# A change to a kernel

A Trainium2 kernel in raw Bass. Each change is traced through the code before it is run; then its result is given, and at the end why.

## The inputs

From the reference program:

~~~python
D_MODEL = 1024
BATCH = 1
SEQ = 1024
DEPTH = 1
DEC_BATCH = 8
DEC_SEQ = 16
PAST_LEN = 128
CHUNK = 64
Q_BLOCK = 128
HEAD_DIM = 64
SB_HEADS = 8
FOX_HEADS = 8
SB_WIDTH = SB_HEADS * HEAD_DIM
FOX_WIDTH = FOX_HEADS * HEAD_DIM
IN_WIDTH = 3 * SB_WIDTH + 3 * FOX_WIDTH + FOX_HEADS
N_GROUPS = 4
EXPERTS_PER_GROUP = 4
N_EXPERTS = N_GROUPS * EXPERTS_PER_GROUP
TOP_K = 2
EXPERT_HIDDEN = 256
N_MOD = 6
RMS_EPS = 1e-6
kernel_name = 'stickbreak_fox_hmoe_stream_step'
_drawn_inputs = setup_inputs
def setup_inputs(seed: int = 0) -> dict:
    key = jax.random.key(seed)
    ks = jax.random.split(key, 32)
    f32 = jnp.float32
    def nrm(k, shape, scale):
        return jax.random.normal(k, shape, f32) * scale
    d = D_MODEL
    return {
        'x_prompt': nrm(ks[0], (BATCH, SEQ, d), 1.0),
        'x_sample': nrm(ks[1], (DEC_BATCH, DEC_SEQ, d), 1.0),
        'cache_sb_k': nrm(ks[2], (DEPTH, DEC_BATCH, SB_HEADS, PAST_LEN, HEAD_DIM), 1.0),
        'cache_sb_v': nrm(ks[3], (DEPTH, DEC_BATCH, SB_HEADS, PAST_LEN, HEAD_DIM), 1.0),
        'cache_fox_k': nrm(ks[4], (DEPTH, DEC_BATCH, FOX_HEADS, PAST_LEN, HEAD_DIM), 1.0),
        'cache_fox_v': nrm(ks[5], (DEPTH, DEC_BATCH, FOX_HEADS, PAST_LEN, HEAD_DIM), 1.0),
        'cache_fox_logf': jax.nn.log_sigmoid(2.0 + nrm(ks[6], (DEPTH, DEC_BATCH, FOX_HEADS, PAST_LEN), 1.0)),
        'c_prompt': nrm(ks[7], (BATCH, d), 1.0),
        'c_sample': nrm(ks[8], (DEC_BATCH, d), 1.0),
        'w_ada': nrm(ks[9], (DEPTH, d, N_MOD * d), d ** -0.5),
        'b_ada': nrm(ks[10], (DEPTH, N_MOD * d), 0.01),
        'g_mix': 1.0 + nrm(ks[11], (DEPTH, d), 0.02),
        'w_in': nrm(ks[12], (DEPTH, d, IN_WIDTH), d ** -0.5),
        'b_f': 2.0 + nrm(ks[13], (DEPTH, FOX_HEADS), 0.1),
        'w_ba': nrm(ks[14], (DEPTH, SB_WIDTH, d), SB_WIDTH ** -0.5),
        'w_bb': nrm(ks[15], (DEPTH, FOX_WIDTH, d), FOX_WIDTH ** -0.5),
        'w_gate': nrm(ks[16], (DEPTH, d, 2 * d), d ** -0.5),
        'b_gate': nrm(ks[17], (DEPTH, 2 * d), 0.01),
        'w_out': nrm(ks[18], (DEPTH, d, d), d ** -0.5),
        'g_moe': 1.0 + nrm(ks[19], (DEPTH, d), 0.02),
        'w_rg': nrm(ks[20], (DEPTH, d, N_GROUPS), d ** -0.5),
        'b_rg': nrm(ks[21], (DEPTH, N_GROUPS), 0.01),
        'w_re': nrm(ks[22], (DEPTH, d, N_EXPERTS), d ** -0.5),
        'b_re': nrm(ks[23], (DEPTH, N_EXPERTS), 0.01),
        'w1': nrm(ks[24], (DEPTH, N_EXPERTS, d, EXPERT_HIDDEN), d ** -0.5),
        'w3': nrm(ks[25], (DEPTH, N_EXPERTS, d, EXPERT_HIDDEN), d ** -0.5),
        'w2': nrm(ks[26], (DEPTH, N_EXPERTS, EXPERT_HIDDEN, d), EXPERT_HIDDEN ** -0.5),
        'g_final': 1.0 + nrm(ks[27], (d,), 0.02),
    }
def setup_inputs(seed=0):
    import zlib
    import numpy as np
    out = dict(_drawn_inputs(seed))
    spreads = {}
    factors = {'b_gate': 22.662,
     'b_rg': 55.438,
     'b_re': 60.634,
     'g_final': 30.141,
     'g_mix': 2.779,
     'cache_fox_logf': 2.843,
     'g_moe': 3.749}
    for name, (base, spread) in spreads.items():
        noise = np.random.default_rng([zlib.crc32(name.encode()), seed]).standard_normal(out[name].shape)
        drawn = base * np.exp(spread * noise) if base else spread * noise
        out[name] = __import__('jax').numpy.asarray(drawn.astype(out[name].dtype))
    for name, factor in factors.items():
        out[name] = (out[name] * factor).astype(out[name].dtype)
    return out
~~~

## The kernel

This version passes the check below. Parts that the changes do not touch are left out, as marked.

~~~python
import concourse.bass as bass
from concourse import mybir
from contextlib import ExitStack
F32 = mybir.dt.float32
F32R = mybir.dt.float32r
BF16 = mybir.dt.bfloat16
I32 = mybir.dt.int32
ACT = mybir.ActivationFunctionType
ALU = mybir.AluOpType
AX = mybir.AxisListType.X
P = 128
D = 1024
KD = D // P
SEQ = 1024
NB, NQ, PAST = 8, 16, 128
T = SEQ + NB * NQ
TT = T // P
CH = 384
NC = T // CH
HD, H = 64, 8
PAIRS = H // 2
PASTS = NB * PAST
SB_Q, SB_K, SB_V = 0, 512, 1024
FX_Q, FX_K, FX_V, FX_F = 1536, 2048, 2560, 3072
NG, EG, NE, EH = 4, 4, 16, 256
SLOT_TILES = 33
MASKED = -1.0e30
EARLY = 1
LO = 32
EPS = 1e-6
class Count:
    def __init__(self, sem, base=0):
        self.sem, self.base, self.n = sem, base, 0
    def inc(self, ins):
        ins.then_inc(self.sem, 1)
        self.n += 1
        return self.value()
    def value(self):
        return self.base + self.n
    def then_wait(self, eng, ins):
        eng.wait_ge(self.sem, self.inc(ins))
def program(nc, x_prompt, x_sample, cache_sb_k, cache_sb_v, cache_fox_k, cache_fox_v, cache_fox_logf,
# ... lines 43 to 45 left out
    scratch = lambda name, shape, dt=F32: nc.dram_tensor(name, shape, dt, kind="Internal").ap()
    ada_d = scratch("ada_d", (6, NB + 1, D))
# ... lines 48 to 61 left out
        def sem(name):
            taken.append(nc.alloc_semaphore(f"{stage}_{name}"))
            return taken[-1]
# ... lines 65 to 68 left out
    with top:
        sb, sem = holder(top, "all")
# ... lines 71 to 75 left out
        cT = slots[:, 0:KD * (NB + 1)].rearrange("p (k n) -> p k n", n=NB + 1)
        G = top.enter_context(nc.psum_tensor("G", [P, 6, 512], F32))
        TB = top.enter_context(nc.psum_tensor("TB", [P, 2, 512], F32))
        def stage_pre(hhi, hlo, wvhi, wvlo, z):
            ctx = ExitStack()
            with ctx:
                sb, sem = holder(ctx, "pre")
                NR = NB + 1
# ... lines 84 to 315 left out
                def _(dve):
# ... lines 317 to 350 left out
                    def low_v(c):
                        dve.wait_ge(v_hi, c + 1)
                        dve.tensor_tensor(wvlo[:, 2 * c:2 * c + 2, :], raw[at_v[c] % RING][:], wvhi[:, 2 * c:2 * c + 2, :].bitcast(F32), ALU.subtract).then_inc(v_lo, 1)
# ... lines 354 to 374 left out
                    for n in range(1, NQT):
# ... lines 376 to 378 left out
                        low(2 * n)
# ... lines 380 to 386 stand in the diff
                right = lambda name, shape, dt=F32: ctx.enter_context(nc.sbuf_tensor(f"proj_{name}", shape, dt, side="right"))
                wraw = [right(f"wraw{j}", [P, KD, P]) for j in range(3)]
                whi = [right(f"whi{j}", [P, KD, P], F32R) for j in range(2)]
                wlo = [right(f"wlo{j}", [P, KD, P], F32R) for j in range(2)]
                cache = [right(f"cache{j}", [P, NB, P]) for j in range(2)]
                past = [right("past0", [P, PASTS]), sb("past1", [P, PASTS])]
                qrow = [right(f"qrow{j}", [P, T]) for j in range(2)]
                full = [sb(f"full{j}", [P, T]) for j in range(2)]
                tok = [sb(f"tok{j}", [P, 3 * 512]) for j in range(2)]
# ... lines 396 to 406 stand in the diff
                k_out = [sem(f"k_out{j}") for j in range(2)]
                t_out = [sem(f"t_out{j}") for j in range(2)]
# ... lines 409 to 427 stand in the diff
                def add(step, chunk):
                    splits[step].append(len(chunks))
                    chunks.append(chunk)
                def add_col(step, u):
                    kind = units[u]
                    if kind[0] == "g":
                        src, m = wg_v[:, :, kind[1] * P:(kind[1] + 1) * P], len(ring)
                    else:
                        col = {("q", 0): SB_Q, ("k", 0): SB_K, ("q", 1): FX_Q, ("k", 1): FX_K}[kind[0:2]] + kind[2] * P
                        src, m = w_v[:, :, col:col + P], len(ring)
                    last_use = max([v for v in ring if ring[v] == m % 2], default=None)
                    ring[u] = m % 2
# ... lines 440 to 446 stand in the diff
                        if u == FIRST_COL + 4:
                            for v in range(u, u + 3):
                                need[v] = len(chunks)
# ... lines 450 to 465 stand in the diff
                def banks(u):
# ... lines 467 to 471 left out
                def _(sp):
                    def load(c):
                        if c >= 3:
                            sp.wait_ge(w_lo, c - 2)
# ... lines 476 to 487 left out
                    def store_f():
                        sp.wait_ge(logf_ready, 1)
                        sp.dma_start(lf_p[0, 0], z[:, 0:SEQ]).then_inc(lf_out, 16)
                        sp.dma_start(lf_s[0].rearrange("b h i -> h b i"), z[:, SEQ:T].rearrange("h (b i) -> h b i", i=NQ)).then_inc(lf_out, 16)
                        sp.wait_ge(F_ready, 1)
                        sp.dma_start(F_d, F[:]).then_inc(lf_out, 16)
                    def load_first():
# ... lines 495 to 497 left out
                        for j, row in enumerate((0, 4)):
                            sp.dma_start(first_q[:, j, :], qk_d[row]).then_inc(first_in, 16)
                    def store(u):
                        kind = units[u]
                        if kind[0] == "v":
# ... lines 503 to 505 left out
                            sp.wait_ge(ev_act, act_n[u])
                            tv = tok[j][:].rearrange("p (c n) -> p c n", n=512)
                            sp.dma_start(v_d[c * 3 * P:(c + 1) * 3 * P, f * 512:(f + 1) * 512].rearrange("(c p) n -> p c n", p=P), tv).then_inc(t_out[j], 16)
                            for i in range(3):
                                t = 3 * c + i
                                if t < TT - 1:
                                    sp.dma_start(o_p[0, 0, :, t * P:(t + 1) * P, :].rearrange("h q d -> q h d"),
                                                 tv[:, i, :].rearrange("q (h d) -> q h d", d=HD)).then_inc(t_out[j], 16)
                                else:
                                    for b in range(NB):
                                        sp.dma_start(o_s[0, b].rearrange("h q d -> q h d"),
                                                     tv[b * NQ:(b + 1) * NQ, i, :].rearrange("q (h d) -> q h d", d=HD)).then_inc(t_out[j], 16)
                        elif kind[0] == "q":
                            j = (q_n[u] - 1) % 2
                            sp.wait_ge(ev_act, act_n[u])
                            sp.dma_start(qk_d[qk_row(kind)], qrow[j][:]).then_inc(q_out[j], 16)
                        elif kind[0] == "k":
# ... lines 523 to 534 stand in the diff
                            if u == NU - 1:
                                sp.dma_start(gate_d[kind[1]], last_gate[:]).then_inc(last_out, 16)
                            else:
                                sp.dma_start(gate_d[kind[1]], full[j][:]).then_inc(g_out[j], 16)
                    def store_k(u):
                        kind = units[u]
                        f, p = kind[1:]
                        j = (t_n[u] - 1) % 2
                        o_p, o_s = (fxk_p, fxk_s) if f else (sbk_p, sbk_s)
                        kt = tok[j][:, 0:T].rearrange("p (t n) -> p t n", n=P)
                        sp.wait_ge(k_turned, k_n[u])
                        for h in range(2):
                            sp.dma_start(o_p[0, 0, 2 * p + h].rearrange("(t p) d -> p t d", p=P), kt[:, 0:TT - 1, h * HD:(h + 1) * HD]).then_inc(t_out[j], 16)
# ... lines 548 to 566 stand in the diff
                    sp.dma_start(cl.rearrange("h (b k) -> h b k", k=PAST), cache_fox_logf[0].rearrange("b h k -> h b k")).then_inc(cl_in, 16)
                    for c in range(3):
                        load(c)
                    for u in range(NU + 2):
                        if u < NU:
                            for c in range(n_split[u - 1] + 3 if u else 3, min(n_split[u] + 3, NCH)):
                                load(c)
                            if units[u][0] == "g" and g_n[u] == 1:
# ... lines 575 to 578 left out
                        if u == NU - 3:
                            load_first()
                        if 1 <= u <= NU:
# ... lines 582 to 584 left out
                                if c + 2 < 8:
                                    load_cache(c + 2)
# ... lines 587 to 602 stand in the diff
                        sp.wait_ge(t_out[j], t_before[j][-1])
                        sp.wait_ge(g_out[j], 16 * (8 if j else 7))
                @block.tensor
                def _(pe):
                    for u in range(1, NU):
                        kind = units[u]
                        g = 3 * (u % 2)
                        if need[u]:
# ... lines 611 to 620 stand in the diff
                                    t = 3 * kind[2] + i
# ... lines 622 to 631 stand in the diff
                                    for c in range(NC):
                                        m = pe.matmul(G[:, g + c, 0:CH], w[r][:, k, :], a[:, k, c * CH:(c + 1) * CH],
                                                      start=k == 0 and q == 0, stop=k == KD - 1 and q == 2)
                        m.then_inc(prod_done, 1)
                @block.scalar
                def _(act):
                    def high(c):
                        _, hi, _, last_use = chunks[c]
                        act.wait_ge(w_in_[c % 3], 16 * (c // 3 + 1))
                        if last_use is not None:
                            act.wait_ge(prod_done, last_use)
# ... lines 643 to 645 left out
                        act.activation(hi, src, ACT.Copy).then_inc(w_hi, 1)
                    for u in range(NU):
                        kind = units[u]
                        if u + 1 < NU:
                            for c in splits[u + 1]:
                                high(c)
                        if u == 0:
                            step = Count(f_act)
# ... lines 654 to 660 stand in the diff
                        if kind[0] == "v":
                            n = t_n[u] - 1
                            if n >= 2:
                                act.wait_ge(t_out[n % 2], t_before[n % 2][n])
                            act.activation(tok[n % 2][:].rearrange("p (c n) -> p c n", n=512), banks(u), ACT.Copy).then_inc(ev_act, 1)
                        elif kind[0] == "q":
# ... lines 667 to 669 left out
                            act.activation(three(qrow[n % 2]), src, ACT.Copy, scale=scale_of(kind)).then_inc(ev_act, 1)
                        elif kind[0] == "k":
# ... lines 672 to 677 left out
                            act.activation(three(full[m % 2]), src, ACT.Copy).then_inc(ev_act, 1)
                        elif kind[0] == "g":
# ... lines 680 to 686 left out
                            act.activation(three(last_gate if u == NU - 1 else full[j]), src, ACT.Sigmoid, bias=vecT[:, kind[1]:kind[1] + 1]).then_inc(ev_act, 1)
                @block.vector
                def _(dve):
                    def low(c):
                        _, hi, lo, last_use = chunks[c]
                        dve.wait_ge(w_hi, c + 1)
                        if last_use is not None:
                            dve.wait_ge(prod_done, last_use)
                        src = wraw[c % 3][:]
# ... lines 696 to 702 stand in the diff
                                x = dve.transpose(out[LO * j:LO * (j + 1), :, LO * i:LO * (i + 1)], src[LO * i:LO * (i + 1), :, LO * j:LO * (j + 1)])
                        return x
                    def forget():
                        step = Count(f_dve)
# ... lines 707 to 710 left out
                        none = lambda n: zero[:, 0:1].to_broadcast([H, n])
                        step.inc(dve.tensor_tensor_scan(F[:, 0:SEQ], z[:, 0:SEQ], none(SEQ), 0.0, ALU.add, ALU.add))
                        for b in range(NB):
                            lo, new = SEQ + b * PAST, SEQ + PASTS + b * NQ
                            step.then_wait(dve, dve.tensor_tensor_scan(F[:, lo:lo + PAST], cl[:, b * PAST:(b + 1) * PAST],
                                                                       none(PAST), 0.0, ALU.add, ALU.add))
                            step.inc(dve.tensor_tensor_scan(F[:, new:new + NQ], z[:, SEQ + b * NQ:SEQ + (b + 1) * NQ],
                                                            none(NQ), F[:, lo + PAST - 1:lo + PAST], ALU.add, ALU.add))
                        dve.wait_ge(f_dve, step.value())
# ... lines 720 to 726 stand in the diff
                        if u == 0:
                            forget()
                        if u and units[u - 1][0] == "k":
                            m, n = k_n[u - 1] - 1, t_n[u - 1] - 1
                            if n >= 2:
                                dve.wait_ge(t_out[n % 2], t_before[n % 2][n])
                            dve.wait_ge(ev_act, act_n[u - 1])
                            turn(tok[n % 2][:, 0:T].rearrange("p (t n) -> p t n", n=P), full[m % 2][:].rearrange("p (t n) -> p t n", n=P)).then_inc(k_turned, 1)
                        c = cache_at(u)
                        if c is not None:
                            dve.wait_ge(cache_in[c % 2], 32 * (c // 2 + 1))
# ... lines 738 to 757 stand in the diff
                both = range(2)
                AHEAD = 2
                WIDE = SEQ + P
                qs = [first_q[:, 0, :], first_q[:, 2, :]]
                ks = [first_q[:, 1, :], sb("ks1", [P, T])[:]]
                kc = [sb(f"kc{j}", [P, PASTS]) for j in both]
                qz = [sb(f"qz{j}", [P, NB, 2 * NQ]) for j in both]
                vt = [sb(f"vt{j}", [P, TT, P]) for j in both]
                vc = [sb(f"vc{j}", [P, NB, P]) for j in both]
                fb0 = sb("fb0", [P, 2, SEQ + 2 * P])
# ... lines 768 to 771 left out
                fb = [fb0[:], stick_rows[:, 0:2 * (SEQ + 2 * P)].rearrange("p (e n) -> p e n", e=2)]
                WT = [sb(f"WT{i}", [P, 2 * (TT - 1), P]) for i in both]
# ... lines 774 to 776 left out
                mnew = [sb(f"mnew{f}", [P, P], BF16) for f in both]
                unit = sb("unit", [P, WIDE])
# ... lines 779 to 784 stand in the diff
                f_in = [sem(f"f_in{j}") for j in both]
# ... lines 786 to 788 left out
                turned, t_taken, pv_done, y_hi, y_lo = sem("turned"), sem("t_taken"), sem("pv_done"), sem("y_hi"), sem("y_lo")
                block = ctx.enter_context(nc.Block())
                steps = [(pr, t) for pr in range(2 * PAIRS) for t in range(TT)]
# ... lines 792 to 849 left out
                def _(sp):
# ... lines 851 to 863 left out
                    def load_v(pr):
# ... lines 865 to 867 left out
                        for half in both:
                            sp.dma_start(vc[j][:, :, half * HD:(half + 1) * HD], src[:, 2 * u + half]).then_inc(v_in[j], 16)
                    def load_f(pr):
                        u, j = pr % PAIRS, pr % 2
                        for e in both:
                            h, row = 2 * u + e, fb[j][:, e, :]
                            sp.dma_start(row[:, 0:SEQ], F_d[h:h + 1, 0:SEQ].to_broadcast([P, SEQ])).then_inc(f_in[j], 16)
                            for b in range(NB):
# ... lines 876 to 882 stand in the diff
                        if pr == 0:
# ... lines 884 to 889 stand in the diff
                                sp.wait_ge(min_ready, n_fx(TT * (pr - 1)))
# ... lines 891 to 894 left out
                            load_v(pr)
# ... lines 896 to 901 stand in the diff
                    sp.wait_ge(blank_out, 16 * (TT + 1))
                @block.tensor
                def _(pe):
                    def scores(n):
                        pr, t = steps[n]
                        f, j = pr // PAIRS, pr % 2
# ... lines 908 to 930 left out
                    def past_and_new(n, at):
# ... lines 932 to 937 left out
                        for odd in both:
                            for b in range(odd, NB, 2):
                                rows = slice(b // 2 * 2 * NQ, (b // 2 + 1) * 2 * NQ)
# ... lines 941 to 959 left out
                    def values(n):
                        pr, t = steps[n]
                        j, y, w = pr % 2, y_use(n), WT[n % 2]
                        if t == 0:
# ... lines 964 to 969 stand in the diff
                                for e in both:
                                    m = pe.matmul(G[side_of[e], 4 + y % 2, (t % 4) * P:(t % 4 + 1) * P], vt[j][:, b, side_of[e]], w[:, 2 * b + e, :],
                                                  start=b == 0, stop=b == nblocks(n) - 1)
                        else:
                            for e in both:
                                pe.matmul(G[side_of[e], 4 + y % 2, 0:P], vt[j][:, TT - 1, side_of[e]], w[:, 2 + e, :], start=True, stop=False)
                            for b in range(NB):
                                new = slice(b * NQ, (b + 1) * NQ)
# ... lines 978 to 983 stand in the diff
                        if fox(i) and i < NS:
# ... lines 985 to 987 left out
                        if fox(i) and i < NS:
# ... lines 989 to 994 stand in the diff
                        lo, hi, at = parts(n)[c]
# ... lines 996 to 1051 left out
                def _(dve):
                    def stick(n):
# ... lines 1054 to 1057 left out
                        for c, (lo, hi, _) in enumerate(parts(n)):
# ... lines 1059 to 1064 left out
                            for e in both:
                                after = 0.0 if top else SC[:, e, first + hi:first + hi + 1]
                                dve.tensor_tensor_scan(SC[:, e, first + lo:first + hi][:, ::-1], R[x % 2][:, e, 0:hi - lo][:, ::-1], unmask[:, ::-1],
                                                       after, ALU.mult, ALU.add).then_inc(scanned, 1)
                        dve.wait_ge(scanned, 2 * n_parts[n + 1])
                        dve.wait_ge(s_ready, n_parts[n + 1])
                        dve.tensor_tensor(s[:, :, 0:w], s[:, :, 0:w], SC[:, :, first + 1:SEQ + 1], ALU.mult).then_inc(sb_ready, 1)
                    def least(n):
                        pr, t = steps[n]
                        w, s, at = keys(n), S[n % (AHEAD + 1)], parts(n)[0][2]
                        if t == 0:
                            dve.wait_ge(f_in[pr % 2], F_DMAS * ((pr - PAIRS) // 2 + 1))
# ... lines 1077 to 1083 left out
                    def invert(n):
# ... lines 1085 to 1088 left out
                        for e in both:
                            dve.tensor_scalar(s[:, e, 0:w], s[:, e, 0:w], ssum[:, at + e:at + e + 1], None, ALU.mult).then_inc(fox_ready, 1)
                    def low_y(n):
                        pr, t = steps[n]
                        dve.wait_ge(y_hi, y_use(n) + 1)
# ... lines 1094 to 1103 stand in the diff
                            least(i + AHEAD)
# ... lines 1105 to 1109 left out
        def stage_merge(yhi, ylo, mhi, mlo, oraw, early, q_place, owhi, owlo):
            ctx = ExitStack()
            with ctx:
# ... lines 1113 to 1124 left out
                w_hi, w_lo, prod_done, m_ready, mix_ready, mix_hi, mix_lo = (sem("mw_hi"), sem("mw_lo"), sem("prod_done"), sem("m_ready"),
# ... lines 1126 to 1128 left out
                NU = 2 * KD
# ... lines 1130 to 1297 left out
        def stage_tail(mhi, mlo, gate_w, gate_b, gate_row, raw, tile_expert, tile_side, token, dest, share, whi, wlo, staged, first):
            ctx = ExitStack()
            with ctx:
# ... lines 1301 to 1349 left out
                w_hi, w_lo, prod_done, gated, x1_ready, squared, rooted, inverted, scaled, h2_ready = (
                    sem("w_hi"), sem("w_lo"), sem("prod_done"), sem("gated"), sem("x1_ready"), sem("squared"), sem("rooted"), sem("inverted"),
# ... lines 1352 to 1367 left out
                NR = NB + 1
# ... lines 1369 to 1376 left out
                def _(sp):
# ... lines 1378 to 1406 left out
                    def load_gate():
                        sp.wait_ge(prod_done, TT)
                        wa_v = w_ada[0].rearrange("(k p) n -> p k n", p=P)
# ... lines 1410 to 1429 left out
                    expert, side = Values(sp, tile_expert, NE - 1), Values(sp, tile_side, 1, 0)
# ... lines 1431 to 1625 left out
                def _(dve):
# ... lines 1627 to 1771 left out
                    col = lambda bank, c: TB[:, bank, c * SLOT_TILES:(c + 1) * SLOT_TILES]
# ... lines 1773 to 1781 left out
        def stage_experts(tile_expert, tile_side, tok, dest, share, first, last):
            ctx = ExitStack()
            with ctx:
# ... lines 1785 to 1826 left out
                def half(b, c):
                    return b[:, c * HK:(c + 1) * HK, :]
                @block.sync
                def _(sp):
                    experts = Values(sp, tile_expert, NE - 1)
                    side = Values(sp, tile_side, 1, 0)
# ... lines 1833 to 1974 left out
                def _(act):
# ... lines 1976 to 2007 left out
                    side = Values(act, tile_side, 1, 0)
# ... lines 2009 to 2035 left out
                def _(dve):
# ... lines 2037 to 2066 left out
                    side = Values(dve, tile_side, 1, 0)
# ... lines 2068 to 2084 left out
                    def total(t):
                        if t == 0:
                            dve.wait_ge(last.g2_in, 16 * (1 + NB))
                        dve.wait_ge(y_in[t], 16)
                        dve.tensor_tensor(y[t], y[t], g2[t // (TT - 1)][:], ALU.mult).then_inc(weighed, 1)
# ... lines 2090 to 2093 left out
                    def norm(t):
# ... lines 2095 to 2099 left out
                        dve.scalar_tensor_tensor(by_half(x1[t]), summed(t), ss[:, t:t + 1], by_half(gf[:]), ALU.mult, ALU.mult).then_inc(o_ready, 1)
# ... lines 2101 to 2107 left out
        first_in, last_out = nc.alloc_semaphore("first_in"), nc.alloc_semaphore("last_out")
        with nc.sbuf_tensor("wide", [P, 2, KD, D], F32R, side="right") as wide:
# ... lines 2110 to 2124 stand in the diff
        share = slots[:, 2 * SLOT_TILES:3 * SLOT_TILES]
        with nc.sbuf_tensor("yhi", [P, KD, T], F32R, side="right") as yhi, nc.sbuf_tensor("ylo", [P, KD, T], F32R, side="right") as ylo, \
                nc.sbuf_tensor("q_place", [P, 3, T], F32, side="right") as q_place, \
                nc.sbuf_tensor("early_raw", [P, 2, 4, P], F32, side="right") as early_raw, \
# ... lines 2129 to 2135 stand in the diff
            mhi = mixed.enter_context(nc.sbuf_tensor("mixhi", [P, KD, T], F32R))
            mlo = mixed.enter_context(nc.sbuf_tensor("mixlo", [P, KD, T], F32R))
            stage_merge(yhi, ylo, mhi, mlo, oraw, early, q_place, whi, wlo)
        with nc.sbuf_tensor("plain", [P, 2, KD, D], F32, side="right") as plain:
# ... lines 2140 to 2164 left out
~~~

## The check

Each version is built for the chip and then run in the instruction-level simulator with its race detector on. The run must end, and the outputs must be finite and agree with the reference within bounds. A version can fail by a data race, a semaphore race, a deadlock, NaN or inf, wrong values, a read of memory that it has not written, or a refusal by the build. The simulator fills memory that was never written with NaN and refuses most reads of bytes that still belong to an earlier tile. The race detector takes semaphore waits and drains, with what follows from them, as order. Queue order serves between TensorE's matmuls and transposes, except in the row-tile case below; on another engine it does not order a compute instruction's write after an earlier compute instruction's read, whatever the distance. It also counts as data races, when nothing orders them, two engines on one PSUM bank and 32-partition quadrant, reads included; two matmuls from different row tiles of one tiling mode into one bank and quadrant; and two Pool instructions in which different Q7 cores both read or both write the same 16 partitions, the cores being counted from each operand's start partition. A wait on an engine's compute instruction covers its earlier compute instructions. Most reads of SBUF or PSUM bytes last written under another tensor's name are refused, padding included.

## Change 1, to the kernel above

~~~diff
--- before.py
+++ after.py
@@ -380,7 +380,7 @@
                         low(2 * n + 1)
                         if n < NQT - 1:
                             finish(n + 1)
-        def stage_project(hhi, hlo, wvhi, wvlo, z, first_q, first_in, last_gate, last_out, ada_raw):
+        def stage_project(hhi, hlo, wvhi, wvlo, z, first_q, first_in, last_gate, last_out):
             ctx = ExitStack()
             with ctx:
                 sb, sem = holder(ctx, "proj")
@@ -396,11 +396,10 @@
                 F = sb("F", [H, SEQ + PASTS + P])
                 zero = sb("zero", [H, 1])
                 e, cl = full[1][0:H, :], cache[0][0:H].rearrange("h b n -> h (b n)")
-                NR = NB + 1
                 w_in_ = [sem(f"w_in{j}") for j in range(3)]
                 cache_in = [sem(f"cache_in{j}") for j in range(2)]
                 cl_in, padded = sem("cl_in"), sem("padded")
-                w_hi, w_lo, prod_done, ev_act, ev_dve = sem("w_hi"), sem("w_lo"), sem("prod_done"), sem("ev_act"), sem("ev_dve")
+                w_hi, w_lo, prod_done, ev_act = sem("w_hi"), sem("w_lo"), sem("prod_done"), sem("ev_act")
                 k_turned, c_turned = sem("k_turned"), sem("c_turned")
                 f_act, f_dve, e_ready, logf_ready, F_ready = sem("f_act"), sem("f_dve"), sem("e_ready"), sem("logf_ready"), sem("F_ready")
                 q_out = [sem(f"q_out{j}") for j in range(2)]
@@ -409,19 +408,16 @@
                 g_out = [sem(f"g_out{j}") for j in range(2)]
                 c_out = [sem(f"c_out{j}") for j in range(2)]
                 lf_out = sem("lf_out")
-                a_in, a_out, a_w = sem("a_in"), sem("a_out"), [sem(f"a_w{j}") for j in range(2)]
-                a_step = sem("a_step")
                 block = ctx.enter_context(nc.Block())
                 w_v = w_in[0].rearrange("(k p) n -> p k n", p=P)
                 wg_v = w_gate[0].rearrange("(k p) n -> p k n", p=P)
                 qk = lambda p: [("q", 0, p), ("k", 0, p), ("q", 1, p), ("k", 1, p)]
                 units = ([("v", 0, c) for c in range(3)] + qk(0) + [("v", 1, c) for c in range(3)] +
                          qk(1) + qk(2) + qk(3) +
-                         [x for c in range(KD) for x in ((("g", 2 * c), ("g", 2 * c + 1)) + ((("a", 2 + c // 2, c % 2),) if c < 6 else ()))])
+                         [("g", c) for c in range(2 * KD)])
                 NU = len(units)
                 FIRST_COL = 3
                 chunks, splits, need, ring = [], [[] for _ in range(NU + 1)], [0] * NU, {}
-                wa_v = w_ada[0].rearrange("(k p) n -> p k n", p=P)
                 def wide_chunk(src, col, c, last_use):
                     return (src[:, 2 * c:2 * c + 2, col:col + 512], wvhi[:, 2 * c:2 * c + 2, :].rearrange("p k n -> p (k n)"),
                             wvlo[:, 2 * c:2 * c + 2, :].rearrange("p k n -> p (k n)"), last_use)
@@ -440,7 +436,7 @@
                     add(step, (src, whi[m % 2][:], wlo[m % 2][:], last_use))
                     need[u] = len(chunks)
                 for u in range(1, NU):
-                    if units[u][0] not in "va":
+                    if units[u][0] != "v":
                         add_col(u, u)
                     if FIRST_COL + 1 <= u < FIRST_COL + 5:
                         add(u, wide_chunk(w_v, FX_V, u - FIRST_COL - 1, FIRST_COL - 1))
@@ -450,16 +446,12 @@
                 NCH = len(chunks)
                 n_split = [sum(len(s) for s in splits[:u + 1]) for u in range(NU + 1)]
                 inv = lambda kinds: [sum(1 for x in units[:u + 1] if x[0] in kinds) for u in range(NU)]
-                act_n, dve_n, k_n, g_n, t_n, a_n = inv("vqkg"), inv("a"), inv("k"), inv("g"), inv("vk"), inv("a")
+                act_n, k_n, g_n, t_n = inv("vqkg"), inv("k"), inv("g"), inv("vk")
                 q_n = inv("q")
                 scale_of = lambda kind: (-1.0 if kind[1] else 1.0) * HD ** -0.5
                 qk_row = lambda kind: 8 * kind[1] + (4 if kind[0] == "k" else 0) + kind[2]
                 cache_at = lambda u: g_n[u] // 2 - 1 if units[u][0] == "g" and g_n[u] % 2 == 0 else None
                 K_UNITS = 8
-                V_DONE = FIRST_COL + 6
-                a_units = [u for u in range(NU) if units[u][0] == "a"]
-                a_bias, a_gain = tok[0][:, 0:6 * P], tok[0][:, 6 * P:8 * P]
-                a_row = lambda n: tok[1][:, n * P:(n + 1) * P]
                 V_STORES, K_STORES = lambda c: 16 * (1 + (3 if c < 2 else 2 + NB)), 16 * (2 + NB)
                 t_bytes = [V_STORES(x[2]) if x[0] == "v" else K_STORES for x in units if x[0] in "vk"]
                 t_before = [[sum(b for i, b in enumerate(t_bytes[:n]) if i % 2 == j) for n in range(len(t_bytes) + 1)] for j in range(2)]
@@ -523,12 +515,6 @@
                             j = (k_n[u] - 1) % 2
                             sp.wait_ge(ev_act, act_n[u])
                             sp.dma_start(qk_d[qk_row(kind)], full[j][:]).then_inc(k_out[j], 16)
-                        elif kind[0] == "a":
-                            _, r, half = kind
-                            sp.wait_ge(ev_dve, dve_n[u])
-                            for j in range(4):
-                                col = half * 512 + j * P
-                                sp.dma_start(ada_d[r, :, col:col + P], a_row(a_n[u] - 1)[LO * j:LO * j + NR, :]).then_inc(a_out, 16)
                         else:
                             j = g_n[u] % 2
                             sp.wait_ge(ev_act, act_n[u])
@@ -548,19 +534,6 @@
                         for b in range(NB):
                             sp.dma_start(o_s[0, b, 2 * p:2 * p + 2].rearrange("h q d -> q h d"),
                                          kt[b * NQ:(b + 1) * NQ, TT - 1, :].rearrange("q (h d) -> q h d", d=HD)).then_inc(t_out[j], 16)
-                    def load_bias():
-                        for j in range(2):
-                            sp.wait_ge(t_out[j], t_before[j][-1])
-                        b_rows = b_ada[:, 2 * D:5 * D].rearrange("a (u j i) -> a j u i", j=4, i=P)
-                        g_rows = g_moe.rearrange("a (u j i) -> a j u i", j=4, i=P)
-                        for j in range(4):
-                            rows = slice(LO * j, LO * (j + 1))
-                            sp.dma_start(a_bias[rows].rearrange("p (u i) -> p u i", i=P), b_rows[:, j].to_broadcast([LO, 6, P])).then_inc(a_in, 16)
-                            sp.dma_start(a_gain[rows].rearrange("p (u i) -> p u i", i=P), g_rows[:, j].to_broadcast([LO, 2, P])).then_inc(a_in, 16)
-                    def load_a(n):
-                        _, r, half = units[a_units[n]]
-                        sp.wait_ge(prod_done, V_DONE if n < 2 else a_units[n - 2])
-                        sp.dma_start(ada_raw[:, n % 2], wa_v[:, :, r * D + half * 512:r * D + (half + 1) * 512]).then_inc(a_w[n % 2], 16)
                     def store_cache(c):
                         sp.wait_ge(c_turned, c + 1)
                         sp.dma_start(kc_d[c], past[c % 2][:]).then_inc(c_out[c % 2], 16)
@@ -587,16 +560,9 @@
                             store(u - 1)
                         if u >= 2 and units[u - 2][0] == "k":
                             store_k(u - 2)
-                        if u in (V_DONE + 5, V_DONE + 9):
-                            load_a((u - V_DONE) // 4 - 1)
-                        if u - 1 in a_units[:4]:
-                            load_a(a_units.index(u - 1) + 2)
-                        if u == a_units[0]:
-                            load_bias()
                     sp.wait_ge(lf_out, 48)
                     for j in range(2):
                         sp.wait_ge(c_out[j], 16 * 4)
-                    sp.wait_ge(a_out, 64 * 6)
                     for j in range(2):
                         sp.wait_ge(q_out[j], 16 * 4)
                         sp.wait_ge(k_out[j], 16 * 4)
@@ -611,10 +577,6 @@
                             pe.wait_ge(w_lo, need[u])
                         if u >= 2:
                             pe.wait_ge(ev_act, act_n[u - 2])
-                        if u >= 2 and dve_n[u - 2]:
-                            pe.wait_ge(ev_dve, dve_n[u - 2])
-                        if kind[0] == "a":
-                            pe.wait_ge(a_w[(a_n[u] - 1) % 2], 16 * ((a_n[u] + 1) // 2))
                         for k in range(KD):
                             if kind[0] == "v":
                                 for i in range(3):
@@ -622,10 +584,6 @@
                                     for q, (a, w) in enumerate(((hhi, wvhi), (hhi, wvlo), (hlo, wvhi))):
                                         m = pe.matmul(G[:, g + i, :], a[:, k, t * P:(t + 1) * P], w[:, k, :],
                                                       start=k == 0 and q == 0, stop=k == KD - 1 and q == 2)
-                            elif kind[0] == "a":
-                                for j in range(4):
-                                    m = pe.matmul(G[LO * j:LO * j + NR, g, 0:P], cT[:, k, :], ada_raw[:, (a_n[u] - 1) % 2, k, j * P:(j + 1) * P],
-                                                  start=k == 0, stop=k == KD - 1)
                             else:
                                 r = ring[u]
                                 for q, (w, a) in enumerate(((whi, hhi), (whi, hlo), (wlo, hhi))):
@@ -654,7 +612,7 @@
                             step.then_wait(act, act.activation(e, z[:], ACT.Abs))
                             step.then_wait(act, act.activation(e, e, ACT.Exp, scale=-1.0))
                             act.activation(e, e, ACT.Ln, bias=1.0).then_inc(e_ready, 1)
-                        if kind[0] != "a" and u:
+                        if u:
                             act.wait_ge(prod_done, u)
                         src = banks(u)[:, :, 0:CH]
                         three = lambda b: b[:].rearrange("p (c n) -> p c n", n=CH)
@@ -696,7 +654,6 @@
                         if len(hi.shape) == 2:
                             src = src.rearrange("p k n -> p (k n)")
                         dve.tensor_tensor(lo, src, hi.bitcast(F32), ALU.subtract).then_inc(w_lo, 1)
-                    a_count = Count(a_step)
                     def turn(out, src):
                         for i in range(4):
                             for j in range(4):
@@ -720,7 +677,6 @@
                         dve.tensor_copy(F[:, 0:1], F[:, 0:1]).then_inc(F_ready, 1)
                     dve.wait_ge(padded, 1)
                     for u in range(NU):
-                        kind = units[u]
                         if u + 1 < NU:
                             for c in splits[u + 1]:
                                 low(c)
@@ -738,20 +694,7 @@
                             if c >= 2:
                                 dve.wait_ge(c_out[c % 2], 16 * (c // 2))
                             turn(past[c % 2][:].rearrange("p (b n) -> p b n", n=P), cache[c % 2][:]).then_inc(c_turned, 1)
-                        if kind[0] == "a":
-                            _, r, half = kind
-                            n = a_n[u] - 1
-                            if n == 0:
-                                dve.wait_ge(a_in, 8 * 16)
-                            dve.wait_ge(prod_done, u)
-                            rows = slice(0, 3 * LO + NR)
-                            row = a_row(n)[rows]
-                            ins = dve.tensor_tensor(row, G[rows, 3 * (u % 2), 0:P], a_bias[rows, n * P:(n + 1) * P], ALU.add)
-                            if r == 4:
-                                a_count.then_wait(dve, ins)
-                                ins = dve.scalar_tensor_tensor(row, row, 1.0, a_gain[rows, half * P:(half + 1) * P], ALU.add, ALU.mult)
-                            ins.then_inc(ev_dve, 1)
-        def stage_items(yhi, ylo, first_q, first_in, last_out, early):
+        def stage_items(yhi, ylo, first_q, first_in, last_out, early, ada_raw):
             ctx = ExitStack()
             with ctx:
                 sb, sem = holder(ctx, "items", (first_in, last_out))
@@ -779,6 +722,15 @@
                 blank_out, early_in, early_split = sem("blank_out"), sem("early_in"), sem("early_split")
                 raw0, hi0, lo0 = early
                 EARLY_AT = 7 * TT
+                NR = NB + 1
+                rows_fb = fb0[:].rearrange("p e n -> p (e n)")
+                a_bias, a_gain = rows_fb[:, 0:6 * P], rows_fb[:, 6 * P:8 * P]
+                a_row = lambda n: rows_fb[:, (8 + n) * P:(9 + n) * P]
+                A_UNITS = [(r, half) for r in (2, 3, 4) for half in both]
+                A_AT = [TT * pr + t for pr in range(3) for t in (7, TT + 2)]
+                a_place = lambda n: G[:, 4 + n // 2 % 2, (1 + n % 2) * P:(2 + n % 2) * P]
+                a_raw_in, a_bias_in, a_done, a_step, a_ready, a_out = (
+                    sem("a_raw_in"), sem("a_bias_in"), sem("a_done"), sem("a_step"), sem("a_ready"), sem("a_out"))
                 qk_in = [sem(f"qk_in{j}") for j in both]
                 kc_in = [sem(f"kc_in{j}") for j in both]
                 v_in = [sem(f"v_in{j}") for j in both]
@@ -876,7 +828,30 @@
                                 sp.dma_start(row[b * NQ:(b + 1) * NQ, SEQ:SEQ + P],
                                              F_d[h:h + 1, SEQ + b * PAST:SEQ + (b + 1) * PAST].to_broadcast([NQ, PAST])).then_inc(f_in[j], 16)
                             sp.dma_start(row[:, SEQ + P:SEQ + 2 * P], F_d[h:h + 1, SEQ + PASTS:SEQ + PASTS + P].to_broadcast([P, P])).then_inc(f_in[j], 16)
+                    wa_v = w_ada[0].rearrange("(k p) n -> p k n", p=P)
+                    def load_bias():
+                        b_rows = b_ada[:, 2 * D:5 * D].rearrange("a (u j i) -> a j u i", j=4, i=P)
+                        g_rows = g_moe.rearrange("a (u j i) -> a j u i", j=4, i=P)
+                        for j in range(4):
+                            rows = slice(LO * j, LO * (j + 1))
+                            sp.dma_start(a_bias[rows].rearrange("p (u i) -> p u i", i=P), b_rows[:, j].to_broadcast([LO, 6, P])).then_inc(a_bias_in, 16)
+                            sp.dma_start(a_gain[rows].rearrange("p (u i) -> p u i", i=P), g_rows[:, j].to_broadcast([LO, 2, P])).then_inc(a_bias_in, 16)
+                    def load_a(n):
+                        r, half = A_UNITS[n]
+                        if n:
+                            sp.wait_ge(a_done, n)
+                        sp.dma_start(ada_raw[:], wa_v[:, :, r * D + half * 512:r * D + (half + 1) * 512]).then_inc(a_raw_in, 16)
+                    def store_a(n):
+                        r, half = A_UNITS[n]
+                        sp.wait_ge(a_ready, n + 1)
+                        for j in range(4):
+                            col = half * 512 + j * P
+                            sp.dma_start(ada_d[r, :, col:col + P], a_row(n)[LO * j:LO * j + NR, :]).then_inc(a_out, 16)
                     for pr in range(2 * PAIRS):
+                        if pr == 2:
+                            load_a(1)
+                        if pr == 3:
+                            load_a(3)
                         if pr >= 2:
                             sp.wait_ge(z_ready, n_parts[TT * (pr - 1)])
                         load_qk(pr)
@@ -884,6 +859,9 @@
                             load_v(0)
                         load_past(pr)
                         if pr >= PAIRS:
+                            if pr == PAIRS:
+                                store_a(5)
+                                sp.wait_ge(a_out, 64 * 6)
                             if pr == PAIRS + 1:
                                 sp.wait_ge(sb_ready, N_SB)
                             if pr >= PAIRS + 2:
@@ -896,6 +874,19 @@
                         if 1 <= pr < 1 + (TT + 1) // 2:
                             for t in (2 * pr - 2, 2 * pr - 1):
                                 sp.dma_start(moe_d[t * P:(t + 1) * P, :], unit[:, 0:D]).then_inc(blank_out, 16)
+                        if pr == 1:
+                            load_a(0)
+                            load_bias()
+                        if pr == 2:
+                            store_a(0)
+                            load_a(2)
+                            store_a(1)
+                        if pr == 3:
+                            store_a(2)
+                            load_a(4)
+                            store_a(3)
+                            load_a(5)
+                            store_a(4)
                         if pr == 2 * PAIRS - 2:
                             for j, w in enumerate((w_ba, w_bb)):
                                 sp.dma_start(raw0[:, j], w[0].rearrange("(k p) n -> p k n", p=P)[:, :, 0:P]).then_inc(early_in, 16)
@@ -964,6 +955,8 @@
                             pe.wait_ge(v_in[j], V_DMAS * (pr // 2 + 1))
                         if t % 4 == 0 and y >= 2:
                             pe.wait_ge(y_lo, y - 1)
+                        if t == 4 and 1 <= pr <= 3:
+                            pe.wait_ge(a_ready, 2 * pr)
                         pe.wait_ge(t_taken, uses[n + 1])
                         if not late(n):
                             for b in range(nblocks(n)):
@@ -978,6 +971,15 @@
                                 for e in both:
                                     m = pe.matmul(G[side_of[e], 4 + y % 2, new], vc[j][:, b, side_of[e]], w[:, e, new], start=False, stop=b == NB - 1)
                         m.then_inc(pv_done, 1)
+                    def modulation(n):
+                        pe.wait_ge(a_raw_in, 16 * (n + 1))
+                        if n % 2 == 0:
+                            pe.wait_ge(y_lo, 3 * (n // 2) + 1)
+                        for k in range(KD):
+                            for j in range(4):
+                                m = pe.matmul(a_place(n)[LO * j:LO * j + NR, :], cT[:, k, :], ada_raw[:, k, j * P:(j + 1) * P],
+                                              start=k == 0, stop=k == KD - 1)
+                        m.then_inc(a_done, 1)
                     for i in range(-AHEAD, NS + 1):
                         if 0 <= i + AHEAD < NS:
                             scores(i + AHEAD)
@@ -989,6 +991,8 @@
                             turn(i, (2, 3))
                         if 0 <= i < N_SB:
                             turn(i)
+                        if i in A_AT:
+                            modulation(A_AT.index(i))
                 @block.scalar
                 def _(act):
                     def source(n, c):
@@ -1094,10 +1098,25 @@
                         t0, w = t // 4 * 4, (t % 4 + 1) * P
                         dve.tensor_tensor(ylo[:, pr, t0 * P:t0 * P + w], G[:, 4 + y_use(n) % 2, 0:w],
                                           yhi[:, pr, t0 * P:t0 * P + w].bitcast(F32), ALU.subtract).then_inc(y_lo, 1)
+                    a_count = Count(a_step)
+                    def modulate(n):
+                        r, half = A_UNITS[n]
+                        rows = slice(0, 3 * LO + NR)
+                        row = a_row(n)[rows]
+                        if n == 0:
+                            dve.wait_ge(a_bias_in, 8 * 16)
+                        dve.wait_ge(a_done, n + 1)
+                        ins = dve.tensor_tensor(row, a_place(n)[rows], a_bias[rows, n * P:(n + 1) * P], ALU.add)
+                        if r == 4:
+                            a_count.then_wait(dve, ins)
+                            ins = dve.scalar_tensor_tensor(row, row, 1.0, a_gain[rows, half * P:(half + 1) * P], ALU.add, ALU.mult)
+                        ins.then_inc(a_ready, 1)
                     dve.wait_ge(masks, FIRST_MASKS)
                     for i in range(-AHEAD, NS + 3):
                         if 0 <= i + 1 < N_SB:
                             stick(i + 1)
+                        if i - 1 in A_AT:
+                            modulate(A_AT.index(i - 1))
                         if 0 <= i - 2 < NS and y_last(i - 2):
                             low_y(i - 2)
                         if fox(i + AHEAD) and i + AHEAD < NS:
@@ -2110,15 +2129,14 @@
             whi, wlo = wide[:, 0], wide[:, 1]
         with nc.sbuf_tensor("last_gate", [P, T], F32, side="right") as last_gate:
             pass
-        with nc.sbuf_tensor("y_place", [P, 2, KD, T], F32R, side="right"), nc.sbuf_tensor("first_q", [P, 3, T], F32, side="right") as first_q:
-            pass
-        with nc.sbuf_tensor("ada_raw", [P, 2, KD, 512], F32, side="right") as ada_raw:
+        with nc.sbuf_tensor("y_place", [P, 2, KD, T], F32R, side="right"), nc.sbuf_tensor("first_q", [P, 3, T], F32, side="right") as first_q, \
+                nc.sbuf_tensor("ada_raw", [P, KD, 512], F32, side="right") as ada_raw:
             pass
         with nc.sbuf_tensor("zf", [H, T], F32) as zf:
             with nc.sbuf_tensor("hhi", [P, KD, T], F32R) as hhi, nc.sbuf_tensor("hlo", [P, KD, T], F32R) as hlo, \
                     nc.sbuf_tensor("wvhi", [P, KD, 512], F32R, side="right") as wvhi, nc.sbuf_tensor("wvlo", [P, KD, 512], F32R, side="right") as wvlo:
                 stage_pre(hhi, hlo, wvhi, wvlo, zf)
-                stage_project(hhi, hlo, wvhi, wvlo, zf, first_q, first_in, last_gate, last_out, ada_raw)
+                stage_project(hhi, hlo, wvhi, wvlo, zf, first_q, first_in, last_gate, last_out)
         tile_expert = sb("tile_expert", [P, SLOT_TILES], I32)
         tile_side = sb("tile_side", [P, SLOT_TILES], I32)
         token, dest = (slots[:, j * SLOT_TILES:(j + 1) * SLOT_TILES].bitcast(I32) for j in range(2))
@@ -2129,7 +2147,7 @@
                 nc.sbuf_tensor("early_hi", [P, 2, 4, P], F32R, side="right") as early_hi, \
                 nc.sbuf_tensor("early_lo", [P, 2, 4, P], F32R, side="right") as early_lo:
             early = (early_raw, early_hi, early_lo)
-            stage_items(yhi, ylo, first_q, first_in, last_out, early)
+            stage_items(yhi, ylo, first_q, first_in, last_out, early, ada_raw)
             oraw = [mixed.enter_context(nc.sbuf_tensor(f"oraw{c}", [P, 2, 512], F32)) for c in range(4)]
             with nc.sbuf_tensor("spent", [P, (KD + 2) * D], F32) as spent:
                 gate_w, gate_b, gate_row = spent[:, 0:KD * D].rearrange("p (k n) -> p k n", n=D), spent[0:1, KD * D:(KD + 1) * D], spent[:, (KD + 1) * D:]
~~~

### Trace

1. Hunks in order.
   - stage_project loses its `ada_raw` argument, NR, `ev_dve`, `a_in`, `a_out`, `a_w`, `a_step`, the "a" units, V_DONE, `a_bias`/`a_row` in `tok`, load_bias, load_a, its share of store, the `a_out` wait, the PE and DVE branches, and `kind` on DVE.
   - stage_items gains `ada_raw`, views of `fb0`, A_UNITS, A_AT, `a_place` in G banks 4 and 5, and six semaphores.
   - SP gains load_bias, load_a, store_a, their calls, and a wait on `a_out` before load_f of pair 4.
   - PE gains modulation and a wait on `a_ready` at t == 4. DVE gains modulate.
   - The tail allocates one-slot `ada_raw` beside `first_q` and passes it to the new stage.

2. Removal from stage_project. Units are now v, q, k, g, so `act_n` covers every unit, and PE's `ev_act >= act_n[u-2]` covers the bank reuse that `ev_dve` once covered. `if u: act.wait_ge(prod_done, u)` holds, as every unit from 1 signals. The printed end waits need `g_out` 8 and 7: 16 gate units with the last going to `last_out` gives 15. Of the counts, `cache_at` reads only `g_n`. Closed.

3. Sizes. TT = 9. `fb0` has 2*1280 = 2560 floats = 20 P per partition; bias uses 6 P, gain 2 P, rows 6 P: 14 P. A_AT = 7, 11, 16, 20, 25, 29, six entries for six units, increasing.

4. Are the unwritten rows of the modulation tile NaN? modulate reads rows 0..104, but the matmuls write only 9 in each quadrant. For n = 0 the tile is bank 4, columns 128..255. Pair 0's t = 1 writes `G[side, 4, 128:256]` over both halves, so the rest holds finite old data of the same tensor. Bank 5 gets the same from t = 5. Only rows `LO*j` to `LO*j+NR` are stored. No NaN from here.

5. Accumulation bits. Each `a_place` group uses start at k == 0 in each of four quadrants and ends at k == 7, with no other PE group interleaved. The Trainium skill (PSUM) says `first_mm` clears bits for the whole bank in the quadrants written, so groups open together in one bank would matter. modulation(0) follows use 0 of bank 4 and runs while use 1 sits in bank 5; modulation(1), at i = 11, runs while use 3 sits in bank 5. No open group is cut.

6. Does the SP order deadlock? load_a(0) is issued in pr = 1; load_a(1) at the top of pr = 2 waits `a_done >= 1`, PE step 7, whose scores(9) needs pair 1, already loaded. load_a(2) waits for step 11, needing scores(13), pair 1. load_a(3) waits for step 16, needing scores(18), pair 2, loaded. load_a(5) waits for step 25, needing scores(27), pair 3, loaded above it. store_a(5) in pr = 4 needs step 29. On PE, step 13's wait `a_ready >= 2` needs modulate(1) at DVE i = 12, behind stick(13), whose scores came at PE i = 11. No cycle on the printed lines.

7. `fb0` reuse: load_f(4) follows `a_out` 64*6 = 384, which equals 6 stores of 4 DMAs at 16. DVE's bias and gain reads precede `a_ready` 6. Closed. `ada_raw` one slot: load_a(n) waits `a_done >= n`, the end of the matmuls that read it. `early_raw` overlays the same region (`yhi`, `ylo` and `q_place` match `y_place` and `first_q` in size), but is loaded in pr = 6, after those waits. The left-side extent of the items buffers cannot be formed from the printed lines.

8. Does anything else use bank 4 or 5 while a modulation tile is live? Uses go `4 + y % 2`, three per pair: y = 0 for t 0..3, y = 1 for t 4..7, y = 2 for t = 8. For n = 0 and 1, `4 + n // 2 % 2` is bank 4; y = 2, step 8, is also bank 4. Columns differ: late values write `0:P`, tiles `P:3P`. The Trainium skill (PSUM) states that two engines on one bank and quadrant collide whatever the columns.

9. Question: is values(8) on PE ordered after modulate(0) on DVE? values(n) runs one iteration behind, so PE goes i = 7: modulation(0); i = 8: scores(10), values(7), turn(8); i = 9: scores(11), values(8). values(8) waits `y_lo >= y - 1` = 1, met by use 0, and `t_taken >= uses[9]`, for turn(8). The added `a_ready` wait needs t == 4 and pr >= 1, so its first trip is step 13; step 8 lacks it. DVE goes i = 7: stick(8); i = 8: stick(9), then `modulate(0)`, which reads `G[rows, 4, 128:256]`. turn(8) needs the `sb_ready` of stick(8), before modulate(0) in DVE's queue. That is no order: PE may write bank 4, quadrants 0..3, while DVE reads it.

10. Could a hidden chain close it? The chain would have to pass modulate(0)'s own `a_ready` or a later DVE signal, such as that of stick(10) or low_y(7). The waits in scores and on ACT are left out, but reuse of the two-deep R buffer by step 10 or 11 asks for scans of steps about 8 or 9, both before modulate(0). Waiting for an earlier DVE instruction does not cover a later one. Nothing printed closes this.

11. The other tile: modulation(1) at PE i = 11. Its y_lo wait exists only for even n. low_y(8), reading `G[:, 4, 0:P]`, is at DVE i = 10, after stick(11); turn(11) on PE needs only stick(11). values(10), in use 3, needs no newer `y_lo`. So PE's write to bank 4 is unordered with DVE's read of use 2. Pairs 1 and 2 repeat both patterns: modulate(2) against step 17 in bank 5, and so on.

12. Weighing: geometry, finite data, semaphore counts and SP order hold. The bank sharing between the modulation tiles and each pair's ninth tile has no `a_ready` wait before the late values and no y_lo wait before odd modulations. The detector counts same-bank, same-quadrant accesses by two engines without order, so the forecast is a data race, first at values(8) against modulate(0); the left-out waits in scores and ACT leave some doubt.

Verdict before the run: it fails with a data race (chance of passing: 23 in 100).

### Result

The version failed with a data race.

~~~text
PsumBankConflict: PSUM bank conflict (core 0): PE WRITE(G) and the earlier DVE READ(G) both use PSUM bank 4, partitions 0-31, and nothing orders them: the earlier instruction is DVE instruction #409 and engine PE is only synchronized with DVE instructions through #405.
Prior Instruction I-8275 : DVE TensorTensor wait:S[items_a_done]>=1 out=[dt.float32@items_fb0_set+1024:[[2560, 105], [1, 128]]] in=[dt.float32@G_set+2176:[[3072, 105], [1, 128]], dt.float32@items_fb0_set:[[2560, 105], [1, 128]]] op=AluOpType.add  update:S[items_a_ready]++1
Current Instruction I-5101 :  PE Matmult wait:S[items_t_taken]>=21 out=[dt.float32@G_set+2048:[[3072, 64], [1, 128]]] in=[dt.float32@items_WT0_set+256:[[2048, 128], [1, 128]], dt.float32@items_vt0_set+1024:[[1152, 128], [1, 64]]] start_tensor_calc=True stop_tensor_calc=False tile_size=(128, 64) tile_position=(0, 0) 
~~~

## Trying a fix

Step 9 found this: DVE #409 is `modulate(0)`, reading `G_set+2176` (bank 4, column 128); PE's write at `G_set+2048`, synchronized only through #405, is `values(8)`. Late values need `a_ready`; step 11's odd modulations need their `y_lo` count.

~~~diff
--- before.py
+++ after.py
@@ -958,4 +958,6 @@
                         if t == 4 and 1 <= pr <= 3:
                             pe.wait_ge(a_ready, 2 * pr)
+                        if t == TT - 1 and pr < 3:
+                            pe.wait_ge(a_ready, 2 * pr + 1)
                         pe.wait_ge(t_taken, uses[n + 1])
                         if not late(n):
@@ -974,6 +976,5 @@
                     def modulation(n):
                         pe.wait_ge(a_raw_in, 16 * (n + 1))
-                        if n % 2 == 0:
-                            pe.wait_ge(y_lo, 3 * (n // 2) + 1)
+                        pe.wait_ge(y_lo, 3 * (n // 2) + 1 + 2 * (n % 2))
                         for k in range(KD):
                             for j in range(4):
~~~

Late steps 8, 17 and 26 now wait for `a_ready` 1, 3 and 5; modulations 1, 3 and 5 wait for `y_lo` 3, 6 and 9, covering uses 2, 5 and 8. Each awaited DVE instruction needs only scores that PE issued earlier, so no cycle shows on the printed lines. The remaining risk is ACT's left-out order and the unseen extent of the buffers under `ada_raw`; a pass is likely. Chance of passing: 85 in 100.

The patched version passed the check.

The run confirms the `a_ready` waits together with the `y_lo` targets; neither hunk ran alone, and the patched version was not run on a chip. It cures the fault with the order that shared banks need, giving up PE's overlap with DVE there. The forecast's "needs only scores" is false: `modulate` also waits for `a_done`, at n = 0 for `a_bias_in`, and `low_y` for `y_hi`. What ACT waits for stands on left-out lines, so the forecast did not trace it.

## Why change 1 failed

The detector's rule decides: two engines on one bank and quadrant need order, whatever the columns. The Trainium skill, PSUM page, agrees; there a collision gives wrong data or error 1004. A chip is harmed when the two overlap in time; the failing version was not run on one. Before the change, `pe.wait_ge(ev_dve, dve_n[u - 2])` in `stage_project` ordered the reuse of these units' banks.

The trace in hindsight. The forecast was right, by the right cause; steps 8 and 9 decided it. The orders in steps 9 to 11 rest partly on left-out lines: where `values` stands in PE's loop and what `scores` and ACT wait for. The message settles step 10's doubt for the first pair: no hidden chain reached that read. Step 11's pair stays likely, since the run stopped earlier; the patched version closes it by waiting for `y_lo` 3 before `modulation(1)`.

To carry over. When work moves into a stage and takes spare columns of PSUM banks already in rotation there, map each bank's users by number, and check that waits or drains, directly or through a chain, order every two accesses by different engines to one bank and quadrant, reads and the odd last tile of each round included.
